# A change to a kernel

A Trainium2 kernel in Tile for eight cores. Each change is traced through the code before it is run; then its result is given, and at the end why.

## The inputs

From the reference program:

~~~python
D_MODEL = 1024
BATCH = 1
SEQ = 512
DEPTH = 2
CHUNK = 64
N_HEADS_DN = 8
HEAD_DIM_DN = 128
KEY_WIDTH = N_HEADS_DN * HEAD_DIM_DN
SHORT_CONV = 4
CONV_CH = D_MODEL
DW_WIDTH = 31
D_FF = 2816
IN_COLS = 4 * KEY_WIDTH + 2 * N_HEADS_DN + 2 * CONV_CH + 2 * D_MODEL
EPS = 1e-6
kernel_name = 'hybrid_gdn_conformer_macaron_trunk'
_drawn_inputs = setup_float32
def setup_float32(seed: int = 0) -> dict:
    key = jax.random.key(0)
    ks = jax.random.split(key, 24)
    def nrm(k, shape, scale):
        return jax.random.normal(k, shape, jnp.float32) * scale
    def gain(k, shape):
        return 1.0 + 0.02 * jax.random.normal(k, shape, jnp.float32)
    dt = jnp.exp(jax.random.uniform(ks[9], (DEPTH, N_HEADS_DN), jnp.float32,
                                    minval=float(np.log(1e-3)), maxval=float(np.log(1e-1))))
    return {
        'x': nrm(ks[0], (BATCH, SEQ, D_MODEL), 1.0),
        'ffn1_norm': gain(ks[1], (DEPTH, D_MODEL)),
        'ffn1_w_gate': nrm(ks[2], (DEPTH, D_MODEL, D_FF), D_MODEL ** -0.5),
        'ffn1_w_up': nrm(ks[3], (DEPTH, D_MODEL, D_FF), D_MODEL ** -0.5),
        'ffn1_w_down': nrm(ks[4], (DEPTH, D_FF, D_MODEL), D_FF ** -0.5),
        'mix_norm': gain(ks[5], (DEPTH, D_MODEL)),
        'w_in': nrm(ks[6], (DEPTH, D_MODEL, IN_COLS), D_MODEL ** -0.5),
        'qkv_conv_w': nrm(ks[7], (DEPTH, SHORT_CONV, 3 * KEY_WIDTH), SHORT_CONV ** -0.5),
        'a_log': jnp.log(jax.random.uniform(ks[8], (DEPTH, N_HEADS_DN), jnp.float32,
                                            minval=1.0, maxval=16.0)),
        'dt_bias': dt + jnp.log(-jnp.expm1(-dt)),
        'head_norm': gain(ks[10], (DEPTH, HEAD_DIM_DN)),
        'w_a_out': nrm(ks[11], (DEPTH, KEY_WIDTH, D_MODEL), KEY_WIDTH ** -0.5),
        'dw_conv_w': nrm(ks[12], (DEPTH, DW_WIDTH, CONV_CH), DW_WIDTH ** -0.5),
        'dw_conv_b': nrm(ks[13], (DEPTH, CONV_CH), 0.02),
        'conv_norm': gain(ks[14], (DEPTH, CONV_CH)),
        'w_b_out': nrm(ks[15], (DEPTH, CONV_CH, D_MODEL), CONV_CH ** -0.5),
        'w_o': nrm(ks[16], (DEPTH, D_MODEL, D_MODEL), D_MODEL ** -0.5),
        'ffn2_norm': gain(ks[17], (DEPTH, D_MODEL)),
        'ffn2_w_gate': nrm(ks[18], (DEPTH, D_MODEL, D_FF), D_MODEL ** -0.5),
        'ffn2_w_up': nrm(ks[19], (DEPTH, D_MODEL, D_FF), D_MODEL ** -0.5),
        'ffn2_w_down': nrm(ks[20], (DEPTH, D_FF, D_MODEL), D_FF ** -0.5),
        'final_norm': gain(ks[21], (D_MODEL,)),
    }
def setup_float32(seed=0):
    import zlib
    import numpy as np
    out = dict(_drawn_inputs(seed))
    spreads = {}
    factors = {'ffn1_norm': 4.189,
     'mix_norm': 3.152,
     'head_norm': 24.451,
     'dw_conv_b': 11.435,
     'conv_norm': 36.358,
     'ffn2_norm': 15.62,
     'final_norm': 20.375}
    for name, (base, spread) in spreads.items():
        noise = np.random.default_rng([zlib.crc32(name.encode()), seed]).standard_normal(out[name].shape)
        drawn = base * np.exp(spread * noise) if base else spread * noise
        out[name] = __import__('jax').numpy.asarray(drawn.astype(out[name].dtype))
    for name, factor in factors.items():
        out[name] = (out[name] * factor).astype(out[name].dtype)
    return out
def setup_inputs():
    return {k: jnp.asarray(v).astype(jnp.bfloat16) for k, v in setup_float32(0).items()}
~~~

## The kernel

This version passes the check below. Parts that the changes do not touch are left out, as marked.

~~~python
import collections
import heapq
import random
import einops
import ml_dtypes
import numpy as np
from concourse import bass, mybir
BF = mybir.dt.bfloat16
F32 = mybir.dt.float32
FR = mybir.dt.float32r
I32 = mybir.dt.int32
ACT = mybir.ActivationFunctionType
OP = mybir.AluOpType
GROUPS = [list(range(8))]
EPS = 1e-6
D = 1024
NL = 2
NB = 4
TB = 128
TO = TB // 8
FF = 352
FT = [(0, 128), (128, 128), (256, 96)]
NLEV = 7
VT = 4
PSB = 8
LAT = {("PE", "ACT"): 0.21, ("PE", "DVE"): 0.21, ("DVE", "PE"): 0.2, ("ACT", "PE"): 0.22, ("POOL", "PE"): 0.25,
       ("DVE", "ACT"): 0.15, ("DVE", "DVE"): 0.135, ("ACT", "DVE"): 0.17, ("ACT", "ACT"): 0.15, ("POOL", "DVE"): 0.1,
       ("POOL", "ACT"): 0.1, ("POOL", "POOL"): 0.11, ("DVE", "POOL"): 0.17, ("ACT", "POOL"): 0.19}
TICK = 3.41333
TICK0 = -1.69
SERVES = {"Exp": (0,), "Tanh": (0, 18), "Silu": (18,), "Softplus": (24,)}
LOAD = 1.29
CORES = ("core_a", "core_b", "hbm")
# ... lines 34 to 49 left out
class _Ref:
    def __init__(self, tile, ops, arr, plo, phi, fshape=None):
        self.tile, self.ops, self.arr, self.plo, self.phi = tile, ops, arr, plo, phi
        self.fshape = fshape
    def _with(self, op, arr, plo=None, phi=None):
        return _Ref(self.tile, self.ops + (op,), arr, self.plo if plo is None else plo, self.phi if phi is None else phi)
    def __getitem__(self, idx):
        if not isinstance(idx, tuple):
            idx = (idx,)
        lo, hi = self.plo, self.phi
        p = idx[0]
        if isinstance(p, slice):
            a, b, _ = p.indices(hi - lo)
            lo, hi = lo + a, lo + b
        arr = self.arr[(slice(None),) + tuple(idx[1:])]
        return self._with(lambda x: x[idx], arr, lo, hi)
    def rearrange(self, pat, **kw):
        return self._with(lambda x: x.rearrange(pat, **kw), einops.rearrange(self.arr, pat, **kw))
    def unsqueeze(self, i):
        return self._with(lambda x: x.unsqueeze(i), np.expand_dims(self.arr, i))
    def to_broadcast(self, shape):
        return self._with(lambda x: x.to_broadcast(shape), np.broadcast_to(self.arr, (1,) + tuple(shape[1:])))
    def bitcast(self, dt):
        return self._with(lambda x: x.bitcast(dt), self.arr)
    @property
    def n(self):
        return int(self.arr.size)
    def mask(self):
        m = np.zeros(self.tile.n, np.uint8)
        m[self.arr.ravel()] = 1
        return int.from_bytes(np.packbits(m).tobytes(), "big")
    def get(self):
        x = self.tile.get()
        for op in self.ops:
            x = op(x)
        return x
class _Tile(_Ref):
    def __init__(self, pool, shape, dt, name, tag=None, bufs=1, psum=False):
        n = int(np.prod(shape[1:]))
        self.n_, self.dt, self.psum, self.pool = n, dt, psum, pool
        self.shape, self.name, self.tag, self.bufs = shape, name, tag, bufs
        self.real, self.hist, self.users, self.left = None, [], set(), 0
        self.alive = False
        super().__init__(self, (), np.arange(n).reshape([1] + list(shape[1:])), 0, shape[0])
    @property
    def n(self):
        return self.n_
    def get(self):
        if self.real is None:
            kw = dict(name=self.name)
            if self.tag:
                kw.update(tag=self.tag)
                if self.bufs:
                    kw.update(bufs=self.bufs)
            self.real = self.pool.tile(self.shape, self.dt, **kw)
        return self.real
class _Op:
    def __init__(self, eng, emit, dur, lat):
        self.eng, self.emits, self.dur, self.lat = eng, [emit], dur, lat
        self.preds, self.succs, self.dma = {}, [], 0.0
        self.inst, self.tiles, self.prio, self.start, self.fin = None, set(), 0.0, 0.0, 0.0
        self.blk, self.manual, self.alt = 0, [], None
        self.cols, self.key, self.func = 0, None, None
class _Recorder:
    ENGS = ("PE", "DVE", "ACT", "POOL", "SP")
    def __init__(self, tc, nc):
        self.tc, self.nc, self.ops, self.open_mm = tc, nc, [], None
        self.blk, self.key = 0, None
    def touch(self, op, ref, write):
        t = ref.tile
        m = ref.mask()
        for (o, om, lo, hi, w) in t.hist:
            if o is not op and (write or w) and lo < ref.phi and ref.plo < hi and om & m:
                op.preds[o] = op.preds.get(o, False) or w
        if write:
            t.hist = [h for h in t.hist if not (h[1] | m == m and ref.plo <= h[2] and h[3] <= ref.phi)]
        t.hist.append((op, m, ref.plo, ref.phi, write))
        t.users.add(op)
        op.tiles.add(t)
    def add(self, eng, emit, dur, reads, writes, lat=0.1):
        op = _Op(eng, emit, dur, lat)
        op.blk, op.key = self.blk, self.key
        for r in reads:
            self.touch(op, r, False)
        for w in writes:
            self.touch(op, w, True)
        self.ops.append(op)
        return op
# ... lines 138 to 154 left out
    def call(self, eng, real, fn, args, kw):
        refs = [a for a in args if isinstance(a, _Ref)]
        out = kw.get("out", args[0] if args else None)
        writes = [out] if isinstance(out, _Ref) else []
        if isinstance(kw.get("accum_out"), _Ref):
            writes.append(kw["accum_out"])
        reads = [r for r in refs + [v for v in kw.values() if isinstance(v, _Ref)] if not any(r is w for w in writes)]
        def res(v):
            return v.get() if isinstance(v, _Ref) else v
        def emit():
            return getattr(real, fn)(*[res(a) for a in args], **{k: res(v) for k, v in kw.items()})
# ... lines 166 to 171 left out
        if eng == "PE":
# ... lines 173 to 176 left out
            grp = self.open_mm
            stop = kw.get("stop", True)
            if grp is not None and grp[1].tile is out.tile and grp[2] < 8:
                op = grp[0]
# ... lines 181 to 183 left out
                for r in reads:
                    self.touch(op, r, False)
                self.touch(op, out, True)
                grp[2] += 1
            else:
# ... lines 189 to 205 left out
        def get(v):
            return v.get() if isinstance(v, _Ref) else v
        def on_act():
            kw = {} if scale is None else {"scale": get(scale)}
            return nc.scalar.activation(out.get(), in_.get(), ACT.Copy, **kw)
        def on_dve():
            if scale is None:
                return nc.vector.tensor_copy(out.get(), in_.get())
            return nc.vector.tensor_scalar(out.get(), in_.get(), get(scale), None, op0=OP.mult)
# ... lines 215 to 224 left out
    def engine(self, eng, real):
        rec = self
        class E:
            def __getattr__(self, fn):
                return lambda *a, **kw: rec.call(eng, real, fn, a, kw)
        return E()
    def link(self):
        ops = self.ops
        for i, o in enumerate(ops):
            o.idx = i
            for p in o.preds:
                p.succs.append(o)
        for o in reversed(ops):
            o.path = max([s.path for s in o.succs], default=0.0) + (o.dur if not o.dma else o.dlat + o.dma + 0.35) + o.lat
    def schedule(self, weight):
# ... lines 240 to 259 left out
        def post(o):
            o.on = o.eng
            for e in (o.alt or (o.eng,)):
                ready[e].append(o)
# ... lines 264 to 267 left out
        def slots_ok(o):
            for t in o.tiles:
                if t.tag and not t.alive:
                    key = id(t.pool), t.tag
                    if free.setdefault(key, t.bufs or PSB) <= 0:
                        return False
                    if free[key] == 1:
# ... lines 275 to 277 left out
                        if q[0] is not t:
                            return False
            return True
        def bank_ok(o, e):
            for t in o.banks:
                if t.last and t.last[0] != e and t.last[1] + LAT.get((t.last[0], e), 0.2) > now + 1e-9:
                    return False
            return True
        while left:
            while done_q and done_q[0][0] <= now + 1e-9:
# ... lines 288 to 293 left out
            for e in self.ENGS:
# ... lines 295 to 315 left out
                for t in o.tiles:
                    if t.tag and not t.alive:
                        t.alive = True
                        free[id(t.pool), t.tag] -= 1
                if o.func and e == "ACT" and table not in SERVES[o.func]:
                    table = SERVES[o.func][0]
                    dur += LOAD
                if e == "PE":
                    todo, at = float(o.cols), now
                    while True:
                        while at >= tick + TICK - 1e-9:
                            full = cols >= 3060
# ... lines 328 to 352 left out
                left -= 1
                progress = True
                heapq.heappush(done_q, (o.fin, o.idx, o))
                for s in o.succs:
# ... lines 357 to 380 left out
    def best(self, trials):
# ... lines 382 to 385 left out
        for i in range(trials):
# ... lines 387 to 393 left out
            self.pen = pen = rng.choice((0.0, 1.0, 2.0, 4.0)) if i < trials // 2 else win[2][2]
            got = self.schedule(lambda o: lead * (NB - 1 - o.blk) + bias.get(o.key or "", 0.0))
            if self.debug:
                print(i, round(lead, 2), round(got[0], 2), round(win[0], 2))
# ... lines 398 to 400 left out
    def emit(self):
# ... lines 402 to 404 left out
        with self.tc.manual_schedule():
            for o, _, e in order:
# ... lines 407 to 411 left out
                for m in o.manual:
                    self.tc.add_manual_dep(o.inst.ins, m.inst.ins.name, mybir.DependencyInfo(mybir.DependencyClass.Sync, mybir.DependencyReason.DATA), reason="bulk load throttle")
def _tables():
# ... lines 415 to 420 left out
    for lev in range(NLEV):
# ... lines 422 to 425 left out
        masks.append(full.reshape(128, -1, 2, s)[:, :, 1].reshape(128, 64))
    ones = np.ones((128, 128), np.float32)
    small = np.concatenate([ident, ones] + masks + [np.tile(np.eye(TO, dtype=np.float32), (8, 64 // TO))], axis=1).astype(ml_dtypes.bfloat16)
    return np.concatenate([u, neg, pos, ident, ones], axis=1), small
def kernel(tc, ins, outs):
    nc = tc.nc
# ... lines 432 to 437 left out
    with contextlib.ExitStack() as st:
        def sb(name, bufs=1):
            return st.enter_context(tc.sbuf_pool(name=name, bufs=bufs))
        cp, wp, rp, kp = sb("const"), sb("weights"), sb("recv"), sb("work")
        psp = st.enter_context(tc.psum_pool(name="ps", bufs=8))
        _emit(tc, nc, ins, out, pid, tab, cp, wp, rp, kp, psp, nsem)
def _emit(tc, nc, ins, out, pid, tab, cp, wp, rp, kp, psp, nsem):
    rec = _Recorder(tc, nc)
    V, S, G, P, SP = (rec.engine(e, r) for e, r in (("DVE", nc.vector), ("ACT", nc.scalar), ("POOL", nc.gpsimd), ("PE", nc.tensor), ("SP", nc.sync)))
    def mm(shape, dt=F32):
        return _Tile(psp, shape, dt, "ps", "ps", None, True)
    gd = mm
    def wk(name, shape, dt=BF, bufs=4):
        return _Tile(kp, shape, dt, name, name, bufs)
    def act(o, i, f, **kw):
        return S.activation(o, i, f, **kw)
    def bc(ap, shape):
        return ap.to_broadcast(shape)
    xg = [[_Tile(rp, [128, 8, TO, 8], BF, f"xg{b}_{i}") for i in range(2)] for b in range(NB)]
    pr = [_Tile(rp, [128, 8, 8, TO], BF, f"pr{b}") for b in range(NB)]
    og = [_Tile(rp, [128, 8, TB], BF, f"og{b}") for b in range(NB)]
    cg = [_Tile(rp, [128, 8, 8, TO], BF, f"cg{b}") for b in range(NB)]
    ca = [_Tile(rp, [128, 8, TO], BF, f"ca{b}") for b in range(NB)]
    mgr = [_Tile(rp, [128, 8, TO], F32, f"mgr{b}") for b in range(NB)]
    shared = [t[:] for L in (*xg, pr, og, cg, ca, mgr) for t in L]
    shared = [t.get() for t in shared]
    with tc.collective(replica_groups=GROUPS, shared_outs=shared, sems=nsem) as cc:
        xin = ins["x"]
        tabs = _Tile(cp, [128, 5 * 128], F32, "tabs")
        tabs_b = _Tile(cp, [128, 6, 128], BF, "tabs_b")
        Ut, negm, posm, onesf = tabs[:, 0:128], tabs[:, 128:256], tabs[:, 256:384], tabs[:, 512:640]
        ident, ones, identf = tabs_b[:, 0, :], tabs_b[:, 1, :], tabs[:, 384:512]
        prow = _Tile(kp, [128, 2, 128], BF, "prow")
        V.memset(prow[:], 0.0)
        wz = _Tile(kp, [128, 512], BF, "wz")
        V.memset(wz[:], 0.0)
        pz = mm([128, 512])
        for i in range(8):
            rec.open_mm = None
            P.matmul(pz[:], wz[:, 0:128], wz[:], start=True, stop=True)
        warm = _Tile(kp, [128, 1], F32, "warm")
        V.memset(warm[:], 0.0)
        act(warm[:], warm[:], ACT.Exp)
        tb3 = tab[1][:, :].rearrange("p (a b) -> p a b", b=128)
        ldx = [_Tile(kp, [128, 1024], BF, "xnat", "fpt", 4) for b in range(NB)]
        def load_x(b):
            SP.dma_start(out=ldx[b][:], in_=xin[0, b * TB:(b + 1) * TB, :])
        load_x(0)
        SP.dma_start(out=tabs_b[:, 0:2, :], in_=tb3[:, 0:2, :])
        SP.dma_start(out=prow[0:16, 0, :], in_=ins["ffn1_norm"][:, :].flatten().rearrange("(a b) -> a b", b=128))
        bulk = []
        def ld(dst, src, throttle=True, depth=2, slow=1.0):
            o = SP.dma_start(out=dst, in_=src)
            o.dma *= slow
            if throttle and len(bulk) >= depth:
                o.preds[bulk[-depth]] = True
                o.manual.append(bulk[-depth])
            if throttle:
                bulk.append(o)
        wgu = {}
        wdn = {}
        def load_gu(l, w, th=True):
            t = _Tile(wp, [128, 2, 8, FF], BF, "wgu", "wgu", 2)
            for i, n in enumerate(("gate", "up")):
                src = ins[f"ffn{w}_w_{n}"][l].rearrange("(k p) f -> p k f", p=128)
                for h in range(2):
                    ld(t[:, i, 4 * h:4 * h + 4, :], src[:, 4 * h:4 * h + 4, :], th)
            wgu[l, w] = t
        def load_dn(l, w, th=True):
            t = _Tile(wp, [128, 3, 1024], BF, "wdn", "wdn", 2)
            src = ins[f"ffn{w}_w_down"][l]
            for k in range(2):
                ld(t[:, k, :], src[k * 128:k * 128 + 128, :], th)
            ld(t[0:96, 2, :], src[256:352, :], th)
            wdn[l, w] = t
        wgs = [_Tile(wp, [128, 8, 130], BF, f"wg{i}") for i in range(2)]
        win, wab, wya, wyb, wo = {}, {}, {}, {}, {}
        def load_mix1(l):
            t = _Tile(wp, [128, 7, 8, 128], BF, "win", "win", 1)
            t2 = wgs[l % 2]
            src = ins["w_in"][l].rearrange("(k p) f -> p k f", p=128)
            for j in range(2):
                SP.dma_start(out=t2[:, :, 128 + j:129 + j], in_=src[:, :, bass.ds(pid + 4096 + 8 * j, 1)]).dma = 0.45
            for seg in range(8):
                if seg == 4 and l == 0:
                    load_small()
                off = seg * 1024 if seg < 4 else 4112 + (seg - 4) * 1024
                for h in range(2):
                    dst = t2[:, 4 * h:4 * h + 4, 0:128] if seg == 3 else t[:, seg - (seg > 3), 4 * h:4 * h + 4, :]
                    ld(dst, src[:, 4 * h:4 * h + 4, bass.ds(pid * 128 + off, 128)], depth=3 if l == 0 else 2, slow=1.92)
            win[l], wab[l] = t, t2
        def load_mix2(l):
            ta = _Tile(wp, [128, 8, 128], BF, "wya", "wya", 1)
            tb = _Tile(wp, [128, 8, 128], BF, "wyb", "wyb", 1)
            to = _Tile(wp, [128, 8, 128], BF, "wo", "wo", 1)
            sb_, sa_ = (ins[n][l].rearrange("(k p) f -> p k f", p=128) for n in ("w_b_out", "w_a_out"))
            for h in range(2):
                ld(tb[:, 4 * h:4 * h + 4, :], sb_[:, 4 * h:4 * h + 4, :], depth=3 if l == 0 else 2, slow=1.92)
            for h in range(2):
                ld(ta[:, 4 * h:4 * h + 4, :], sa_[:, 4 * h:4 * h + 4, :], depth=3 if l == 0 else 2, slow=1.92)
            so = ins["w_o"][l].rearrange("(k p) f -> p k f", p=128)
            for h in range(2):
                ld(to[:, 4 * h:4 * h + 4, :], so[:, 4 * h:4 * h + 4, :], depth=3 if l == 0 else 2, slow=1.92)
            wya[l], wyb[l], wo[l] = ta, tb, to
        sel = tabs_b[:, 5, 64:64 + TO]
        def nmask(lev):
            return tabs_b[:, 2 + lev // 2, 64 * (lev % 2):64 * (lev % 2) + 64].rearrange("p (g s) -> p g s", s=1 << lev)
        load_gu(0, 1, False)
        load_x(1)
        load_dn(0, 1, False)
        xo_all = _Tile(wp, [TO, NB, 1024], BF, "xo", "ddw", 1)
        xo_nat = [xo_all[:, b, :] for b in range(NB)]
        SP.dma_start(out=tabs_b[:, 2:6, :], in_=tb3[:, 2:6, :])
        SP.dma_start(out=xo_all[:], in_=xin[0, :, :].rearrange("(b s) d -> s b d", s=TB)[bass.ds(pid * TO, TO), :, :])
        load_x(2)
        SP.dma_start(out=tabs[:], in_=tab[0][:, :])
        load_x(3)
        for i, n in enumerate(("mix_norm", "conv_norm", "ffn2_norm")):
            SP.dma_start(out=prow[16 + 16 * i:32 + 16 * i, 0, :], in_=ins[n][:, :].flatten().rearrange("(a b) -> a b", b=128))
        SP.dma_start(out=prow[64:72, 0, :], in_=ins["final_norm"][:].rearrange("(a b) -> a b", b=128))
        adb = _Tile(cp, [128, 2, 2], BF, "adb")
        def load_small():
            SP.dma_start(out=prow[0:62, 1, :], in_=ins["dw_conv_w"][:, :, :].flatten().rearrange("(a b) -> a b", b=128))
            SP.dma_start(out=prow[62:64, 1, :], in_=ins["dw_conv_b"][:, :])
            SP.dma_start(out=prow[64:66, 1, :], in_=ins["head_norm"][:, :])
            qcw = ins["qkv_conv_w"][:, :, :].rearrange("l t (s c) -> (l t) s c", c=1024)
            for i in range(3):
                SP.dma_start(out=prow[66 + 8 * i:74 + 8 * i, 1, :], in_=qcw[:, i, bass.ds(pid * 128, 128)])
            SP.dma_start(out=adb[:, 0, :], in_=ins["a_log"][:, :].flatten().partition_broadcast(128))
            SP.dma_start(out=adb[:, 1, :], in_=ins["dt_bias"][:, :].flatten().partition_broadcast(128))
        load_mix1(0)
        load_mix2(0)
        load_gu(0, 2)
        load_dn(0, 2)
        for l in range(1, NL):
            load_gu(l, 1)
            load_dn(l, 1)
            load_mix1(l)
            load_mix2(l)
            load_gu(l, 2)
            load_dn(l, 2)
        pcol = _Tile(cp, [128, 2, 128], F32, "pcol")
        def pcols(i, lo, hi):
            pt = gd([128, 128], BF)
            P.transpose(pt[:, lo:hi], prow[lo:hi, i, :], ident[lo:hi, lo:hi])
            V.tensor_copy(pcol[:, i, lo:hi], pt[:, lo:hi])
        def nw(kind, l):
            o = {"f1": 0, "mix": 16, "conv": 32, "f2": 48, "fin": 64}[kind] + 8 * l
            return pcol[:, 0, o:o + 8]
        def wb(kind, l, n):
            return bc(nw(kind, l).unsqueeze(2), [128, 8, n])
        dtb = _Tile(cp, [128, 2], F32, "dtb")
        negA = _Tile(cp, [128, 2], F32, "negA")
        hn2 = _Tile(cp, [128, 2], F32, "hn2")
        pcolh = _Tile(cp, [128, 62], F32, "pcolh")
        dwb2 = _Tile(cp, [128, 2], F32, "dwb2")
        mhalf = _Tile(cp, [128, TO], F32, "mhalf")
        V.memset(mhalf[:], -0.5)
        def params():
            pcols(0, 0, 72)
            pcols(1, 0, 90)
            V.tensor_copy(dtb[:], adb[:, 1, :])
            act(negA[:], adb[:, 0, :], ACT.Exp)
            V.tensor_scalar(negA[:], negA[:], -1.0, None, op0=OP.mult)
            V.tensor_scalar(dwb2[:], pcol[:, 1, 62:64], 2.0, None, op0=OP.mult)
            V.tensor_scalar(pcolh[:], pcol[:, 1, 0:62], 0.5, None, op0=OP.mult)
            V.tensor_scalar(hn2[:], pcol[:, 1, 64:66], 0.5, None, op0=OP.mult)
        diag_dw, diag_sc = {}, {}
        def build_diag(l):
            d = _Tile(wp, [128, 31 - VT, 128], BF, "ddw", "ddw", 1)
            s = _Tile(wp, [128, 3, 4, 128], BF, "dsc", "dsc", 1)
            for k in range(3):
                for t in range(4):
                    c = 66 + 8 * k + 4 * l + t
                    rec.flex(s[:, k, t, :], ident, pcol[:, 1, c:c + 1])
            for t in range(VT, 31):
                rec.flex(d[:, t - VT, :], ident, pcolh[:, 31 * l + t:31 * l + t + 1])
            diag_dw[l], diag_sc[l] = d, s
        xs = [_Tile(cp, [128, 8, TO], F32, f"xs{b}") for b in range(NB)]
        cq = [_Tile(cp, [128, 3, 3 + NB * TB], BF, "cq")] * NL
        cd = [_Tile(cp, [128, 30 + NB * TB], BF, "cd")] * NL
        for l in range(1):
            V.memset(cq[l][:, :, 0:3], 0.0)
            V.memset(cd[l][:, 0:30], 0.0)
        Sbf, S32 = {}, {}
        sems = list(cc.sems)
        nx = [0]
        def xch(dst, src, **kw):
            s = sems[nx[0]]
            nx[0] += 1
            def emit():
                d = dst.get()
                inc = cc.remote_dma_broadcast_einops(d, src.get(), remote_sem=s, **kw)
                cc.wait_inc(s, inc, acquire=[d])
            o = rec.add("POOL", emit, 0.06, [src], [dst], 0.4)
            o.dma, o.dlat = dst.n * 256 / 355e3, 0.35
        cur = {}
        gi = [0] * NB
        def rstd_from(ms, n):
            rs = wk("rstd", [128, TO], F32)
            G.tensor_tensor(rs[:, 0:n], ms, mhalf[:, 0:n], op=OP.pow)
            return rs
        sqs = [_Tile(kp, [128, 8, 128], BF, f"sqs{i}") for i in range(NB)]
        for i, t in enumerate(sqs):
            (V, G)[i % 2].memset(t[:], 0.0)
        def rstd_col(b, src):
            sq = sqs[b]
            V.tensor_tensor(sq[:, :, 0:TO], src, src, op=OP.mult)
            ps = gd([128, 1])
            for k in range(8):
                P.matmul(ps[:], sq[:, k, :], ones[:, 0:1], start=(k == 0), stop=(k == 7))
            ms = wk("nms", [128, 1], F32)
            V.tensor_scalar(ms[:], ps[:], 1.0 / D, EPS, op0=OP.mult, op1=OP.add)
            rs = wk("nrs", [128, 1], F32)
            G.tensor_tensor(rs[:], ms[:], mhalf[:, 0:1], op=OP.pow)
            return rs
        def ssum_bc(b, src):
            rs = rstd_col(b, src)
            dg = wk("ndg", [128, TO], FR)
            rec.flex(dg[:], identf[:, 0:TO], rs[:, 0:1])
            pb = gd([128, TO])
            P.matmul(pb[:], onesf.bitcast(FR), dg[:], start=True, stop=True)
            return pb
        def norm_own(b, kind, l):
            rs = ssum_bc(b, xs[b][:])
            xw = wk("nxw", [128, 8, TO], F32)
            G.tensor_tensor(xw[:], xs[b][:], wb(kind, l, TO), op=OP.mult)
            xn = wk("nxn", [128, TO, 8])
            V.tensor_tensor(xn[:].rearrange("p t k -> p k t"), xw[:], bc(rs[:].unsqueeze(1), [128, 8, TO]), op=OP.mult)
            return xn
        def gather_x(b, kind, l):
            xn = norm_own(b, kind, l)
            dst = xg[b][gi[b] % 2]
            gi[b] += 1
            xch(dst[:], xn[:], repeat="R p t k -> S p R t k")
            cur[b] = ("g", dst)
        def rhs(b, k):
            kind, t = cur[b]
            return t[:, :, :, k].rearrange("p a b -> p (a b)") if kind == "g" else t[:, k, :]
        def start(b):
            xt = cg[b][:].rearrange("p a b c -> p a (b c)")
            scr = xg[b][0][:].rearrange("p a b c -> p (a b c)")
            ss = wk("ss", [128, 2], F32)
            act(scr[:, 0:576], ldx[b][:, 0:576], ACT.Square, accum_out=ss[:, 0:1])
            V.scalar_tensor_tensor(scr[:, 576:1024], ldx[b][:, 576:1024], 1.0, ldx[b][:, 576:1024], op0=OP.mult, op1=OP.mult, accum_out=ss[:, 1:2])
            ms = wk("ms0", [128, 1], F32)
            V.tensor_scalar(ms[:], ss[:, 0:1], 1.0 / D, EPS, op0=OP.mult, op1=OP.add)
            V.scalar_tensor_tensor(ms[:], ss[:, 1:2], 1.0 / D, ms[:], op0=OP.mult, op1=OP.add)
            rs = rstd_from(ms[:], 1)
            xn = og[b][:].rearrange("p a b -> p (a b)")
            V.tensor_scalar(xn[:], ldx[b][:], rs[:, 0:1], None, op0=OP.mult)
            if b == 0:
                w0 = _Tile(kp, [128, 8], F32, "w0")
                pw = gd([128, 8], BF)
                P.transpose(pw[:], prow[0:8, 0, :], ident[0:8, 0:8])
                V.tensor_copy(w0[:], pw[:])
                W0.append(w0)
            w0 = W0[0]
            for lo, hi in ((0, 5), (5, 8)):
                pt = mm([128, hi - lo, 128], BF)
                for k in range(lo, hi):
                    P.transpose(pt[:, k - lo, :], xn[:, k * 128:(k + 1) * 128], ident)
                if lo == 0:
                    V.tensor_tensor(xt[:, lo:hi, :], pt[:], bc(w0[:, lo:hi].unsqueeze(2), [128, hi - lo, 128]), op=OP.mult)
                else:
                    for k in range(lo, hi):
                        rec.flex(xt[:, k, :], pt[:, k - lo, :], w0[:, k:k + 1], only="ACT")
            cur[b] = ("l", xt)
        W0 = []
        def own(b):
            pt = gd([128, 8, TO], BF)
            for k in range(8):
                P.transpose(pt[:, k, :], xo_nat[b][:, k * 128:(k + 1) * 128], tabs_b[0:TO, 0, 0:TO])
            V.tensor_copy(xs[b][:], pt[:])
        def ffn(b, l, w):
            W, Wd = wgu[l, w], wdn[l, w]
            h = wk("h", [128, 3, TB])
            pt2 = mm([128, 2, 96])
            for k in range(8):
                P.matmul(pt2[:], rhs(b, k), W[:, :, k, 256:352], start=(k == 0), stop=(k == 7))
            t = wk("ft1", [128, 96], F32, bufs=3)
            act(t[:], pt2[:, 0, :], ACT.Tanh, scale=0.5)
            p = wk("fp1", [128, 96], F32, bufs=2)
            V.scalar_tensor_tensor(p[:], t[:], 1.0, pt2[:, 0, :], op0=OP.add, op1=OP.mult)
            ht = wk("fh1", [128, 96])
            V.tensor_tensor(ht[:], p[:], pt2[:, 1, :], op=OP.mult)
            ps = mm([128, 4, TB])
            for i in range(2):
                for j in range(2):
                    for k in range(8):
                        P.matmul(ps[:, 2 * i + j, :], W[:, i, k, j * 128:j * 128 + 128], rhs(b, k), start=(k == 0), stop=(k == 7))
            t = wk("ft2", [128, 2, TB], F32, bufs=3)
            act(t[:], ps[:, 0:2, :], ACT.Tanh, scale=0.5)
            p = wk("fp2", [128, 2, TB], F32, bufs=2)
            V.scalar_tensor_tensor(p[:], t[:], 1.0, ps[:, 0:2, :], op0=OP.add, op1=OP.mult)
            V.tensor_tensor(h[:, 0:2, :], p[:], ps[:, 2:4, :], op=OP.mult)
            pth = gd([96, 128], BF)
            P.transpose(pth[:], ht[:], ident)
            rec.flex(h[0:96, 2, :], pth[:])
            pt = wk("fpt", [128, 1024])
            for mp in range(2):
                ps = mm([128, 512])
                for kk, (o, n) in enumerate(FT):
                    P.matmul(ps[:], h[0:n, kk, :], Wd[0:n, kk, 512 * mp:512 * mp + 512], start=(kk == 0), stop=(kk == 2))
                rec.flex(pt[:, 512 * mp:512 * mp + 512], ps[:])
            pn = pr[b][:].rearrange("p a b c -> p (a b c)")
            xch(pn, pt[:], rearrange="R (S t) f -> S (R t) f")
            ps = gd([128, 8, TO])
            for k in range(8):
                P.matmul(ps[:, k, :], pn[:, 128 * k:128 * k + 128], sel, start=True, stop=True)
            V.scalar_tensor_tensor(xs[b][:], ps[:], 0.25, xs[b][:], op0=OP.mult, op1=OP.add)
        M = {}
        def m_proj(b, l):
            m = M[b] = {}
            W = win[l]
            off = b * TB
            def projn(s0, n):
                ps = mm([128, n, TB])
                for j in range(n):
                    for k in range(8):
                        P.matmul(ps[:, j, :], W[:, s0 + j, k, :], rhs(b, k), start=(k == 0), stop=(k == 7))
                return ps
            ps = projn(0, 3)
            rec.flex(cq[l][:, :, 3 + off:3 + off + TB], ps[:])
            pab = gd([128, 130])
            for k in range(8):
                P.matmul(pab[:], rhs(b, k), wab[l][:, k, :], start=(k == 0), stop=(k == 7))
            m["ab"] = pab[:, 128:130]
            t = wk("gt", [128, 128], F32, bufs=2)
            act(t[:], pab[:, 0:128], ACT.Tanh, scale=0.5)
            sg = wk("sg", [128, 128])
            V.scalar_tensor_tensor(sg[:], t[:], 1.0, pab[:, 0:128], op0=OP.add, op1=OP.mult)
            m["sg"] = sg
            ps = projn(3, 4)
            t = wk("tg", [128, 3, TB])
            act(t[:], ps[:, 1:4, :], ACT.Tanh, scale=0.5)
            V.scalar_tensor_tensor(cd[l][:, 30 + off:30 + off + TB], t[:, 0, :], 1.0, ps[:, 0, :], op0=OP.add, op1=OP.mult)
            m["tg"] = t
        def m_conv(b, l):
            off = b * TB
            qkv = wk("qkv", [128, 3, TB])
            ps = mm([128, 3, TB])
            for i in range(3):
                for t in range(4):
                    P.matmul(ps[:, i, :], diag_sc[l][:, i, t, :], cq[l][:, i, off + t:off + t + TB], start=(t == 0), stop=(t == 3))
            th = wk("sct", [128, 3, TB], F32, bufs=2)
            act(th[:], ps[:], ACT.Tanh, scale=0.5)
            V.scalar_tensor_tensor(qkv[:], th[:], 1.0, ps[:], op0=OP.add, op1=OP.mult)
            M[b]["qkv"] = qkv
        def m_dw(b, l):
            off = b * TB
            w = pcol[:, 1, 31 * l:31 * l + 31]
            def tap(t):
                return cd[l][:, off + t:off + t + TB]
            acc = wk("dacc", [128, TB], F32, bufs=3)
            V.tensor_scalar(acc[:], tap(0), w[:, 0:1], dwb2[:, l:l + 1], op0=OP.mult, op1=OP.add)
            for t in range(1, VT):
                V.scalar_tensor_tensor(acc[:], tap(t), w[:, t:t + 1], acc[:], op0=OP.mult, op1=OP.add)
            ps = mm([128, TB])
            for t in range(VT, 31):
                P.matmul(ps[:], diag_dw[l][:, t - VT, :], tap(t), start=(t == VT), stop=(t == 30))
            cr = wk("cr", [128, TB])
            V.scalar_tensor_tensor(cr[:], acc[:], 0.5, ps[:], op0=OP.mult, op1=OP.add)
            xch(ca[b][:], cr[:], rearrange="R p (S t) -> S p R t")
        def m_cn(b, l):
            rs = ssum_bc(b, ca[b][:])
            cw = wk("cw", [128, 8, TO], F32, bufs=2)
            G.tensor_tensor(cw[:], ca[b][:], wb("conv", l, TO), op=OP.mult)
            cn = wk("cn", [128, 8, TO], F32, bufs=2)
            V.tensor_tensor(cn[:], cw[:], bc(rs[:].unsqueeze(1), [128, 8, TO]), op=OP.mult)
            th = wk("cth", [128, 8, TO], F32, bufs=2)
            act(th[:], cn[:], ACT.Tanh, scale=0.5)
            cs = wk("cs", [128, 8, TO])
            V.scalar_tensor_tensor(cs[:], th[:], 1.0, cn[:], op0=OP.add, op1=OP.mult)
            xch(cg[b][:], cs[:], repeat="R p k t -> S p R k t")
        def m_gate(b, l):
            m = M[b]
            ab = m["ab"]
            beta = wk("beta", [128, 1], F32)
            act(beta[:], ab[:, 1:2], ACT.Tanh, scale=0.5)
            g = wk("g", [128, 1], F32)
            act(g[:], ab[:, 0:1], ACT.Softplus, bias=dtb[:, l:l + 1])
            gr = wk("gr", [128, 2], FR)
            V.tensor_scalar(gr[:], bc(g[:], [128, 2]), negA[:, l:l + 1], None, op0=OP.mult)
            V.tensor_scalar(beta[:], beta[:], 0.5, 0.5, op0=OP.mult, op1=OP.add)
            pg = gd([128, 2])
            P.matmul(pg[:], Ut.bitcast(FR), gr[:], start=True, stop=True)
            gcc = wk("gcc", [128, 1], F32)
            V.tensor_copy(gcc[:], pg[:, 0:1])
            gB = wk("gB", [128, 128], FR, bufs=2)
            V.tensor_scalar(gB[:], onesf, gr[:, 0:1].bitcast(F32), None, op0=OP.mult)
            pr_ = gd([128, 128])
            P.matmul(pr_[:], gB[:], Ut.bitcast(FR), start=True, stop=True)
            d1 = wk("d1", [128, 128], F32, bufs=2)
            d2 = wk("d2", [128, 128], F32, bufs=2)
            V.scalar_tensor_tensor(d2[:], pr_[:], gcc[:, 0:1], posm, op0=OP.subtract, op1=OP.add)
            V.scalar_tensor_tensor(d1[:], pr_[:], gcc[:, 0:1], negm, op0=OP.subtract, op1=OP.add)
            dec = wk("dec", [128, 128])
            act(dec[:], d2[:], ACT.Exp, scale=-1.0)
            decT = wk("decT", [128, 128])
            act(decT[:], d1[:], ACT.Exp)
            eg = wk("eg", [128, 128], F32)
            act(eg[:], pr_[:], ACT.Exp)
            s4 = wk("s4", [128, 1], F32)
            V.tensor_tensor(s4[:], pr_[:, 127:128], gcc[:], op=OP.subtract)
            act(s4[:], s4[:], ACT.Exp)
            egc = wk("egc", [128, 1], F32)
            act(egc[:], gcc[:], ACT.Exp)
            m.update(beta=beta, decT=decT, dec=dec, eg=eg, s4=s4, egc=egc)
        def m_prep(b, l):
            m = M[b]
            qkv = m["qkv"]
            kT = qkv[:, 1, :]
            nk, nv = gd([128, 128], BF), gd([128, 128], BF)
            P.transpose(nk[:], kT, ident)
            P.transpose(nv[:], qkv[:, 2, :], ident)
            scr = wk("scrk", [128, 128], bufs=2)
            ssk = wk("ssk", [128, 1], F32)
            act(scr[:], nk[:], ACT.Square, accum_out=ssk[:])
            V.tensor_scalar(ssk[:], ssk[:], 4e-6, None, op0=OP.add)
            rk = rstd_from(ssk[:], 1)
# ... lines 859 to 864 left out
            V.tensor_scalar(s2[:], s2[:], 0.5, None, op0=OP.mult)
            pk = gd([128, 128])
            P.matmul(pk[:], kT, kT, start=True, stop=True)
            Mx = wk("Mx", [128, 128])
            V.scalar_tensor_tensor(Mx[:], pk[:], s1[:, 0:1], m["dec"][:], op0=OP.mult, op1=OP.mult)
# ... lines 870 to 874 left out
            rec.flex(vb[:], nv[:], s2[:, 0:1])
            pa = gd([128, 128])
            P.matmul(pa[:], kT, qkv[:, 0, :], start=True, stop=True)
            att = wk("att", [128, 128])
            V.tensor_tensor(att[:], pa[:], m["decT"][:], op=OP.mult)
            q2 = wk("q2", [128, TB], bufs=2)
            G.tensor_tensor(q2[:], qkv[:, 0, :], qkv[:, 0, :], op=OP.mult)
            pq = gd([128, 1])
            P.matmul(pq[:], q2[:], ones[:, 0:1], start=True, stop=True)
            eq = wk("eq", [128, 1], F32)
            V.tensor_scalar(eq[:], pq[:], EPS * 128.0, 4e-6 * EPS * 128.0, op0=OP.mult, op1=OP.add)
            qd = wk("qd", [128, 128])
            G.tensor_tensor(qd[:], qkv[:, 0, :], m["eg"][:], op=OP.mult)
            m.update(kbg=kbg, kd=kd, vb=vb, Mx=Mx, att=att, qd=qd, eq=eq)
        def m_inv(b, l):
            m = M[b]
            Mx = m["Mx"]
            TT = wk("TT", [128, 128])
            rec.flex(TT[:], ident)
            T = None
            for lev in range(NLEV):
                n = 1 << lev
                def half(t):
                    return t.rearrange("p (g h s) -> p g h s", h=2, s=n)[:, :, 1, :]
                Y = wk("Y", [128, 64 // n, n])
                pY = gd([128, 64 // n, n])
                P.matmul(pY[:], Mx[:], half(TT[:]), start=True, stop=True)
                V.tensor_tensor(Y[:], pY[:], nmask(lev), op=OP.mult)
                if lev == 0:
                    V.tensor_tensor(half(TT[:]), Y[:], half(TT[:]), op=OP.add)
                else:
                    pTT = gd([128, 64 // n, n])
                    P.matmul(pTT[:], T[:], Y[:], start=True, stop=True)
                    V.tensor_tensor(half(TT[:]), pTT[:], half(TT[:]), op=OP.add)
                if lev < NLEV - 1:
                    pT = gd([128, 128], BF)
                    P.transpose(pT[:], TT[:], ident)
                    T = wk("T", [128, 128])
                    rec.flex(T[:], pT[:])
            m["TT"] = TT
            pW = gd([128, 128])
            P.matmul(pW[:], m["kbg"][:], TT[:], start=True, stop=True)
            nw_ = wk("nw", [128, 128])
            rec.flex(nw_[:], pW[:], -1.0)
            m["nw"] = nw_
        def m_rec(b, l):
            m = M[b]
            oT = wk("oT", [128, TB])
            first, last = b == 0, b == NB - 1
            pv = gd([128, 128])
            P.matmul(pv[:], m["TT"][:], m["vb"][:], start=True, stop=first)
            if not first:
                P.matmul(pv[:], m["nw"][:], Sbf[l][:], start=False, stop=True)
            vp = wk("vp", [128, 128])
            rec.flex(vp[:], pv[:])
            po = gd([128, 128])
            if not first:
                P.matmul(po[:], m["qd"][:], Sbf[l][:], start=True, stop=False)
            P.matmul(po[:], m["att"][:], vp[:], start=first, stop=True)
            if not last:
                pS = gd([128, 128])
                P.matmul(pS[:], m["kd"][:], vp[:], start=True, stop=True)
                nb = wk("Sbf", [128, 128], bufs=3)
                nf = wk("S32", [128, 128], F32, bufs=3)
                if first:
                    rec.flex(nb[:], pS[:])
# ... lines 941 to 945 left out
                Sbf[l], S32[l] = nb, nf
            scr = wk("scro", [128, 128], bufs=2)
            so = wk("so", [128, 1], F32)
            act(scr[:], po[:], ACT.Square, accum_out=so[:])
            V.scalar_tensor_tensor(so[:], so[:], 1.0 / 128, m["eq"][:, 0:1], op0=OP.mult, op1=OP.add)
            rs = rstd_from(so[:], 1)
            on = wk("on", [128, 128])
            V.scalar_tensor_tensor(on[:], po[:], rs[:, 0:1], m["sg"][:], op0=OP.mult, op1=OP.mult)
            pt = gd([128, 128], BF)
            P.transpose(pt[:], on[:], ident)
            rec.flex(oT[:], pt[:], hn2[:, l:l + 1])
            xch(og[b][:], oT[:], repeat="R p f -> S p R f")
        def m_yb(b, l):
            m = M[b]
            ps = mm([128, TB])
            for k in range(8):
                P.matmul(ps[:], wyb[l][:, k, :], cg[b][:, :, k, :], start=(k == 0), stop=(k == 7))
            mb = wk("mb", [128, TB])
            V.scalar_tensor_tensor(mb[:], m["tg"][:, 2, :], 1.0, ps[:], op0=OP.add, op1=OP.mult)
            m["mb"] = mb
        def m_ya(b, l):
            m = M[b]
            ps = mm([128, TB])
            for k in range(8):
                P.matmul(ps[:], wya[l][:, k, :], og[b][:, k, :], start=(k == 0), stop=(k == 7))
            ma = wk("ma", [128, TB])
            V.scalar_tensor_tensor(ma[:], m["tg"][:, 1, :], 1.0, ps[:], op0=OP.add, op1=OP.mult)
            mg = wk("mg", [128, TB])
            V.scalar_tensor_tensor(mg[:], m["mb"][:], 0.5, ma[:], op0=OP.mult, op1=OP.add)
            xch(pr[b][:].rearrange("p a b c -> p a (b c)"), mg[:], repeat="R p f -> S p R f")
        def m_out(b, l):
            ps = mm([128, TB])
            mga = pr[b][:].rearrange("p a b c -> p a (b c)")
            for k in range(8):
                P.matmul(ps[:], wo[l][:, k, :], mga[:, k, :], start=(k == 0), stop=(k == 7))
            ob = wk("ob", [128, TB], F32, bufs=2)
            rec.flex(ob[:], ps[:], 0.5)
            xch(mgr[b][:], ob[:], rearrange="R p (S t) -> S p R t")
            V.tensor_tensor(xs[b][:], xs[b][:], mgr[b][:], op=OP.add)
        def final(b):
            xw = wk("xwf", [128, 8, TO], bufs=2)
            V.tensor_tensor(xw[:], xs[b][:], wb("fin", 0, TO), op=OP.mult)
            rs = rstd_col(b, xs[b][:])
            fs = _Tile(kp, [TO, 8, 128], BF, "fs", "fpt", 4)
            for h in range(2):
                pt = gd([TO, 4, 128], BF)
                for k in range(4):
                    P.transpose(pt[:, k, :], xw[:, 4 * h + k, :], ident)
# ... lines 994 to 998 left out
        def at(name, fn, b, l, *a):
            rec.blk, rec.key = b, f"{name}{b}{l}"
            fn(b, *a)
        B = range(NB)
        for b in B:
            at("start", start, b, 0)
            if b == 0:
                rec.blk = NB - 1
                params()
        for b in B:
            at("own", own, b, 0)
        for l in range(NL):
            for b in B:
                at("ffn1", ffn, b, l, l, 1)
                at("gx", gather_x, b, l, "mix", l)
            rec.blk, rec.key = NB - 1, f"diag{l}"
            build_diag(l)
            for b in B:
# ... lines 1017 to 1036 left out
~~~

## The check

Each version is built for the chip and then run in the instruction-level simulator with its race detector on. The run must end, and the outputs must be finite and agree with the reference within bounds. A version can fail by a data race, a semaphore race, a deadlock, NaN or inf, wrong values, a read of memory that it has not written, or a refusal by the build. The simulator fills memory that was never written with NaN and refuses most reads of bytes that still belong to an earlier tile. Tile gives a tile its slot at its first write; tiles of one tag take their slots in the order in which the code first writes them, while other ready work may be reordered; a deadlock over slots is found when the kernel is built.

## Change 1, to the kernel above

~~~diff
--- before.py
+++ after.py
@@ -637,17 +637,16 @@
             rs = wk("rstd", [128, TO], F32)
             G.tensor_tensor(rs[:, 0:n], ms, mhalf[:, 0:n], op=OP.pow)
             return rs
-        sqs = [_Tile(kp, [128, 8, 128], BF, f"sqs{i}") for i in range(NB)]
-        for i, t in enumerate(sqs):
-            (V, G)[i % 2].memset(t[:], 0.0)
+        identD = _Tile(cp, [128, TO], F32, "identD")
+        V.tensor_scalar(identD[:], sel, 1.0 / D, None, op0=OP.mult)
         def rstd_col(b, src):
-            sq = sqs[b]
-            V.tensor_tensor(sq[:, :, 0:TO], src, src, op=OP.mult)
-            ps = gd([128, 1])
-            for k in range(8):
-                P.matmul(ps[:], sq[:, k, :], ones[:, 0:1], start=(k == 0), stop=(k == 7))
+            sq = wk("sq", [128, 8, TO])
+            V.tensor_tensor(sq[:], src, src, op=OP.mult)
+            ps = gd([128, 8, TO])
+            P.matmul(ps[:], ones, sq[:], start=True, stop=True)
             ms = wk("nms", [128, 1], F32)
-            V.tensor_scalar(ms[:], ps[:], 1.0 / D, EPS, op0=OP.mult, op1=OP.add)
+            junk = wk("nj", [128, 8, TO], bufs=2)
+            V.scalar_tensor_tensor(junk[:], ps[:], EPS * D / 8, bc(identD[:].unsqueeze(1), [128, 8, TO]), op0=OP.add, op1=OP.mult, accum_out=ms[:])
             rs = wk("nrs", [128, 1], F32)
             G.tensor_tensor(rs[:], ms[:], mhalf[:, 0:1], op=OP.pow)
             return rs
~~~

### Trace

1. Hunks in order.
 - `sqs` (four tiles [128, 8, 128] BF in `kp`) and their memsets on V and G go.
 - `identD` ([128, 16] F32 in `cp`, no tag) is written once by V from `sel` times 1/D.
 - In `rstd_col`, `sq` becomes `wk("sq", [128, 8, TO])`: tag "sq", 4 slots.
 - `ps` grows from [128, 1] to [128, 8, 16] F32, tag "ps". Eight matmuls become one, with `ones` stationary and `sq` moving.
 - `junk` (tag "nj", 2 slots, BF) is new. `ms` (tag "nms") is now written as `accum_out` of a `scalar_tensor_tensor`.

2. The bytes behind `sel`. It is `tabs_b[:, 5, 64:64 + TO]`, flat columns 704 to 719. `small` concatenates `ident` (0-127), `ones` (128-255), seven masks of 64 (256-703), then `np.tile(np.eye(TO), (8, 64 // TO))` at 704-767. Six rows of 128 make 768, which agrees. The tile repeats the 16x16 identity 8 times down and 4 times across, so `sel[p, t]` is 1 where p % 16 == t and 0 elsewhere. Partition 0 selects t=0, partition 17 selects t=1, partition 127 selects t=15. `identD` therefore holds 1/1024 at (p, p % 16); both 1 and 1/1024 are exact.

3. Is `sel` written before `identD` reads it? `SP.dma_start(out=tabs_b[:, 2:6, :], in_=tb3[:, 2:6, :])` is recorded well above the new line. `touch` compares masks: row 5, columns 64-79, overlaps rows 2 to 5, with overlapping partitions, so the V op gets the DMA as a predecessor. The names `sel`, `V`, `cp` and `D` are bound in `_emit` or the module before use. The bytes and the order are both there.

4. Matmul arithmetic. TensorE computes `lhsT.T @ rhs`. Stationary `ones` is `tabs_b[:, 1, :]`, [128, 128] BF of ones, loaded by the `tabs_b[:, 0:2, :]` DMA. Moving `sq[:]` is [128, 8, 16] BF, 128 columns. Then ps[m, k, t] = sum over p of sq[p, k, t], the same for all 128 values of m. All 128 output partitions and all 128 columns are written. The output is 128 x 4 = 512 bytes per partition, inside a 2 KiB bank. `start=True, stop=True` on a fresh tile is the whole group, so no older written-bit matters. A three-dimensional output with a three-dimensional moving operand also matches element for element: (8, 16) against (8, 16).

5. Does `call` merge this matmul with another? The printed test is `grp[1].tile is out.tile`; every `gd` call makes a new `_Tile`, so another group's tile is never this one. The lines that open the group are left out.

6. Vector arithmetic. The op yields (ps + EPS*D/8) * identD, summed. The immediate is 1e-6 x 1024 / 8 = 1.28e-4.
 - Partition 0: only t=0 survives; eight values of k give (sum_k ps[0,k,0] + 8 x 1.28e-4)/1024 = S_0/1024 + 1e-6.
 - Partition 5: t=5, giving S_5/1024 + 1e-6.
 - Partition 127: t=15, giving S_15/1024 + 1e-6.
 
 The old `ms` on partitions 0-15 was S_t/D + EPS, so the values agree there. On partitions 16-127 the old value was EPS alone; now it repeats a valid mean square, finite and positive for the power of -0.5.

7. Could the repeated values on partitions 16-127 leak into `ssum_bc`? `rec.flex(dg[:], identf[:, 0:TO], rs[:, 0:1])` multiplies by `identf[:, 0:TO]`, which is zero on rows 16 and up. `dg` keeps rs[t] only at (t, t) for t < 16, and `onesf` sums partitions, so `pb[m, t]` = rs[t], as before. `final` works on [TO, ...] tiles; its use of `rs` is left out, but partitions 0 to 15 carry the same quantity as before.

8. Does `accum_out` add onto stale bytes of `ms`, and does it take op1 = mult as its reduction? `start` answers for this same builder call: `ss` is never initialised and receives a sum of squares from `scalar_tensor_tensor(... op0=OP.mult, op1=OP.mult, accum_out=ss[:, 1:2])`, then divided by D. The reduction is thus an additive sum from a fresh start. There the operand is two-dimensional; here it is [128, 8, 16] per op. The destination is one element per partition, and the Trainium skill describes the Vector accumulator as a per-partition variable, with each partition streaming along its free dimension. A sum over both k and t fits one element; a sum over t alone would need eight. The rank remains a form without a printed precedent.

9. Operand legality. `ps` is the only PSUM tensor input; `identD` is in SBUF. That respects the Trainium skill's PSUM page: at most one PSUM tensor input per VectorE instruction. `junk` is BF in SBUF, so no narrow PSUM write arises. The accumulator goes to F32 `ms`, and `start` likewise pairs a BF output with an F32 accumulator, which answers the low-precision question. The broadcast `identD[:].unsqueeze(1)` gives (1, 1, 16), then (1, 8, 16): a step of zero in a middle dimension of a read. All tensors start at partition 0, so no SBUF inputs start in differing quadrants.

10. Dependencies on `ms`, `junk` and `sq`. `call` appends `kw["accum_out"]` to `writes`, so `touch` records `ms` as written, and the G `pow` that reads `ms[:]` follows it. The read list excludes both written refs and keeps `ps[:]` and the broadcast ref; its mask comes from broadcast indices 0-15, all of `identD`. The G op is on another engine and waits through the recorded dependence. `sq` is fully written by V (8 x 16) before the matmul reads it; no padding columns 16-127 exist to be uninitialised.

11. Slots. "sq" has 4 slots; each tile has one writer and one reader, the matmul, which frees it. "nj" has 2 slots; each tile is touched by the one op, so it ends with that op. The op takes "nj" and "nms" together: `slots_ok` tests every tile before any `free[...] -= 1`, so no half-held pair appears in the printed lines. "nms" is freed by the G `pow`, which needs an "nrs" slot, freed by the `dg` op in its turn. None of these consumers waits for a later "sq" or "nj" tile. Could "nj" close a cycle? Its holder finishes unconditionally, so it cannot. Part of `slots_ok` is left out.

12. Removed parts and space. The memsets wrote only `sqs`, and no printed line reads it any more. The four tiles gave back 4 x 2048 = 8192 bytes per partition; the additions are 4 x 256 + 2 x 256 + 64 = 1600 bytes, so space shrinks. No semaphore from `sems` is taken or dropped, since `xch` is untouched; bank waits follow the recorded dependence of V on the matmul.

13. Weighing. No fault was found in order, memory, values or slots. The riskiest new access is the three-dimensional `accum_out=ms[:]`; the one-element-per-partition destination and the uninitialised-sum use in `start` close it, with some doubt left over the extra dimension. The forecast is a pass, with wrong values or a build refusal at that instruction as the remaining risk.

Verdict before the run: it passes the check (chance of passing: 87 in 100).

### Result

The version passed the check.

## Why change 1 passed

A near version produced NaN or inf:

~~~text
concourse.bass_interp.WorkerFailure: Worker process crashed during simulation: 1 (exit code 1), 2 (exit code 1), 3 (exit code 1), 4 (exit code 1), 5 (exit code 1), 6 (exit code 1), 7 (exit code 1), 8 (exit code 1)
Worker 1 raised bass_rust.NonfiniteError: nrs_586 has 112 nonfinite elements, 87.5%
(The other workers' errors are in this exception's `raised`, and on stderr.)
~~~

From that version to this one:

~~~diff
--- before.py
+++ after.py
@@ -639,5 +639,5 @@
             return rs
         identD = _Tile(cp, [128, TO], F32, "identD")
-        V.tensor_scalar(identD[:], identf[:, 0:TO], 1.0 / D, None, op0=OP.mult)
+        V.tensor_scalar(identD[:], sel, 1.0 / D, None, op0=OP.mult)
         def rstd_col(b, src):
             sq = wk("sq", [128, 8, TO])
~~~

The easiest place to break was the content of `identD` on partitions 16 to 127. The new `ms` is a masked sum: `V.scalar_tensor_tensor(junk[:], ps[:], EPS * D / 8, bc(identD[:]...), op0=OP.add, op1=OP.mult, accum_out=ms[:])`. EPS sits inside the product, so a partition whose `identD` row is all zero gets exactly 0, with no EPS left over. `G.tensor_tensor(rs[:], ms[:], mhalf[:, 0:1], op=OP.pow)` then raises 0 to -0.5, which is inf.

The near version built `identD` from `identf[:, 0:TO]`, a slice of the 128-wide identity. Its rows 16 to 127 are zero: 112 rows of 128, 87.5%. That is the message's count, on `nrs`, the tile that pow writes.

This version reads `sel`, which `_tables` packs as `np.tile(np.eye(TO), (8, 64 // TO))`. `sel` is the first TO of those columns, and each of its rows p has one 1, at column p % 16, so every partition receives S_t/1024 + 1e-6, which is positive. In `ssum_bc`, the factor `identf[:, 0:TO]` then zeroes the repeated finite values on rows 16 and up. Times inf those zeros would give NaN. The old code kept EPS on those rows through `op1=OP.add`.

On a chip. No chip run of this version is shown, and a pass in the simulator leaves that open.

The trace in hindsight. The forecast was right. Steps 2 and 6 decided it: the tiled identity, then positive values on partitions 0, 5 and 127; step 7 shows why the repeats do no harm. Recounted: columns 704 to 719, 1.28e-4, 8192 bytes returned against 1600 added all hold. Step 11 is too narrow in naming the `dg` op as what frees "nrs": that holds in `ssum_bc`, while `final` calls `rstd_col` directly and uses `rs` in lines left out. The run settles step 8's doubt for the simulator: the accumulator over a three-dimensional operand gives the sum the code needs. Steps 5, 7 and 11 touch left-out lines (group opening, the end of `final`, part of `slots_ok`) and say so for each. Step 7 asked only whether finite repeats leak and did not mention that zero rows would have met inf there.

To carry over. When a masked multiply-and-sum replaces a sum that had EPS added afterwards, check on every partition that the mask row is nonzero before a negative power, including partitions a later zero mask discards.
